# A change to a kernel

A Trainium2 kernel in raw Bass. Each change is traced through the code before it is run; then its result is given, and at the end why.

## The inputs

From the reference program:

~~~python
D_MODEL = 1024
BATCH = 1
SEQ = 512
DEPTH = 2
DEC_BATCH = 8
DEC_SEQ = 4
PAST_LEN = 1024
PAGE_SIZE = 128
N_META = 16
CHUNK = 128
M_HEADS = 4
M_DK = 128
M_DV = 128
F_HEADS = 8
F_DH = 64
R_HEADS = 4
R_DK = 128
R_DV = 128
ROPE_BASE = 10000.0
LRU_WIDTH = 512
LRU_BLOCKS = 8
LRU_BDIM = LRU_WIDTH // LRU_BLOCKS
LRU_C = 8.0
CONV_W = 4
D_FF = ((8 * D_MODEL // 3 + 255) // 256) * 256
EVEN_COLS = (M_HEADS * M_DK, M_HEADS * M_DK, M_HEADS * M_DV, M_HEADS * M_DV, M_HEADS, M_HEADS,
             F_HEADS * F_DH, F_HEADS * F_DH, F_HEADS * F_DH, F_HEADS)
ODD_COLS = (R_HEADS * R_DK, R_HEADS * R_DK, R_HEADS * R_DV, R_HEADS * R_DV, LRU_WIDTH, LRU_WIDTH)
MIX_EVEN = M_HEADS * M_DV + F_HEADS * F_DH
MIX_ODD = R_HEADS * R_DV + LRU_WIDTH
EPS = 1e-6
kernel_name = "hybrid_mlstm_fox_retnet_rglru_decode_step"
~~~

The reference program's inputs, by name, type and shape:

~~~text
x_prompt: float32 [1, 512, 1024]
x_sample: float32 [8, 4, 1024]
cache_fox_k: float32 [80, 128, 8, 64]
cache_fox_v: float32 [80, 128, 8, 64]
cache_fox_logf: float32 [80, 128, 8]
state_mlstm_C: float32 [8, 4, 128, 128]
state_mlstm_n: float32 [8, 4, 128]
state_mlstm_m: float32 [8, 4]
state_ret_S: float32 [8, 4, 128, 128]
state_lru_h: float32 [8, 512]
state_lru_conv: float32 [8, 3, 512]
page_table: int32 [8, 8]
meta_tokens: float32 [16, 1024]
w_in_even: float32 [1024, 3600]
b_mlstm_i: float32 [4]
b_mlstm_f: float32 [4]
b_fox_f: float32 [8]
w_out_even: float32 [1024, 1024]
w_in_odd: float32 [1024, 3072]
ret_ln_g: float32 [4, 128]
conv_w: float32 [4, 512]
conv_b: float32 [512]
lru_wa: float32 [8, 64, 64]
lru_ba: float32 [512]
lru_wx: float32 [8, 64, 64]
lru_bx: float32 [512]
lru_lambda: float32 [512]
w_out_odd: float32 [1024, 1024]
norm_g: float32 [2, 4, 1024]
ffn_wg: float32 [2, 1024, 2816]
ffn_wu: float32 [2, 1024, 2816]
ffn_wd: float32 [2, 2816, 1024]
~~~

## The kernel

This version passes the check below. Parts that the changes do not touch are left out, as marked.

~~~python
from contextlib import ExitStack
import numpy as np
import concourse.bass as bass
from concourse import mybir
F32 = mybir.dt.float32
F32R = mybir.dt.float32r
I32 = mybir.dt.int32
ALU = mybir.AluOpType
ACT = mybir.ActivationFunctionType
AX_X = mybir.AxisListType.X
D = 1024
KC = D // 128
META, SEQ = 16, 512
TP = META + SEQ
NB, TS = 8, 4
NS = NB * TS
T = TP + NS
HALF = T // 2
MH = 4
FH, FD = 8, 64
# ... lines 21 to 82 left out
GAMMA4 = [float(np.exp(4 * np.log1p(-np.exp2(-5.0 - h)))) for h in range(4)]
def hybrid_decoder(nc, io):
    ctx = ExitStack()
    sems = {}
    def sem(name):
        sems[name] = sems.get(name, 0) + 1
        return ctx.enter_context(nc.semaphore(f"{name}_{sems[name]}"))
# ... lines 90 to 95 left out
    V, A, G, PE = nc.vector, nc.scalar, nc.gpsimd, nc.tensor
# ... lines 97 to 99 left out
    ones = sb("ones", [128, 128])
# ... lines 101 to 109 left out
    banks = [psum[:, i * 512:(i + 1) * 512] for i in range(8)]
# ... lines 111 to 115 left out
    def head_row(heads, hd, m=128):
# ... lines 117 to 132 left out
        def _(dve):
            for s in tile_full + tile_free + hid_split + k_done:
                dve.sem_inc(s, 1)
            nc.vector.memset(eps[:, :], EPS)
# ... lines 137 to 146 left out
    def gate_up_unit(wg, wu):
        g, u_ = w_view(wg), w_view(wu)
        def src(slot, u):
            dst = ring[:, slot, 0:2 * KC * 128].rearrange("p (a k n) -> p a k n", a=2, k=KC)
            return [(dst[:, 0], g[:, :, bass.ds(u * 128, 128)]), (dst[:, 1], u_[:, :, bass.ds(u * 128, 128)])]
        return src
    def send(sp, unit, slot, u):
        for dst, src in unit(slot, u):
            sp.dma_start(dst, src).then_inc(w_full[slot], 16)
# ... lines 156 to 183 left out
    def project(unit, loads, iters, kc, x, dst, first, pieces, then=None, silu=None, beside=None, normed=False,
# ... lines 185 to 204 left out
        next_high, next_low, _ = splitters(following[0], following[1], pieces, following[2]) if following else (None,) * 3
# ... lines 206 to 213 left out
        with nc.Block() as block:
            @block.sync
            def _(sp):
                with sp.Fori(0, iters - 1) as i:
                    for slot in range(2):
                        for p in range(2):
                            sp.wait_ge(low_done[p], i * 2 + (s0 + slot + 1))
                        send(sp, unit, slot, i * 2 + (2 + slot))
                for slot in range(2):
                    for p in range(2):
                        sp.wait_ge(low_done[p], s0 + 2 * (iters - 1) + slot + 1)
                    if then is not None:
                        send(sp, then, slot, slot)
# ... lines 227 to 254 left out
            def _(act):
                def turn(i, more):
                    for q in range(4):
# ... lines 258 to 265 left out
                        nc.scalar.activation(silu[:, slot, :], silu[:, slot, :], ACT.Silu).then_inc(silu_done[slot], 1)
# ... lines 267 to 280 left out
            def _(dve):
                def turn(i, more):
                    for q in range(4):
# ... lines 284 to 298 left out
                        elif whole or p:
                            step, at = (4, first + q) if whole else (2, first + slot)
                            for half in range(2):
                                cols_ = slice(half * HALF, (half + 1) * HALF)
                                out = dst[:, bass.ds(i * step + at, 1), cols_].rearrange("p a t -> p (a t)")
# ... lines 304 to 331 left out
            def _(pool):
                if beside is not None:
                    beside(pool)
                if silu is None:
                    return
                with pool.Fori(0, iters) as i:
                    for slot in range(2):
# ... lines 339 to 341 left out
                        hh, hl = (a[:, bass.ds(i * 2 + slot, 1), :].rearrange("p a t -> p (a t)") for a in dst)
                        nc.gpsimd.tensor_copy(hh, silu[:, slot, :])
                        nc.gpsimd.drain()
                        nc.gpsimd.tensor_tensor(hl, silu[:, slot, :], hh.bitcast(F32),
                                                ALU.subtract).then_inc(hid_split[slot], 1)
    def put_pieces(stack, side="left"):
        return [place(stack, f"w_{x}", [128, 2, FC // 2 * 128], F32R, side) for x in ("high", "low")]
    def put_split(stack, name, chunks, side):
# ... lines 350 to 356 stand in the diff
        with nc.Block() as block:
            if sync is not None:
                block.sync(sync)
            @block.tensor
            def _(pe):
                for j, (ins, _) in enumerate(jobs):
                    if j >= 8:
                        pe.wait_ge(free[j % 2], n0[j % 2] + (j - 8) // 2 + 1)
                    for src, col in ins:
                        k, m = src.shape[0], src.shape[-1]
                        last = nc.tensor.matmul(banks[j % 8][0:m, col:col + k], src, ident[0:k, 0:k],
                                                start=True, stop=True, is_transpose=True)
                    last.then_inc(full[j % 2], 1)
            @block.vector
            def _(dve):
                for j in range(0, len(jobs), 2):
                    dve.wait_ge(full[0], n0[0] + j // 2 + 1)
                    jobs[j][1](lambda d, s: nc.vector.tensor_copy(d, s), banks[j % 8]).then_inc(free[0], 1)
            @block.scalar
            def _(act):
                for j in range(1, len(jobs), 2):
                    act.wait_ge(full[1], n0[1] + j // 2 + 1)
                    jobs[j][1](lambda d, s: nc.scalar.copy(d, s), banks[j % 8]).then_inc(free[1], 1)
        tr_n[0] += (len(jobs) + 1) // 2
        tr_n[1] += len(jobs) // 2
# ... lines 382 to 387 left out
    def sums_of_squares(pe, sq, chunks, ready, base, first_bank, done=None):
        for j in range(chunks):
            pe.wait_ge(ready, base + j + 1)
            for half in range(2):
                last = nc.tensor.matmul(banks[first_bank + half][:, 0:HALF], ones[:, :],
# ... lines 393 to 396 left out
    def norm(o, post, pre, sq, dst=None, upcoming=None, beside=None, pool_work=None):
        a, b = posts[0], pres[0]
        posts[0] += o is not None
        pres[0] += dst is not None
        with nc.Block() as block:
            if beside is not None:
                block.sync(beside)
            @block.scalar
            def _(act):
# ... lines 406 to 417 left out
                if dst is None:
                    return
                for k in range(KC):
                    if o is not None:
                        act.wait_ge(n_h, KC * a + k + 1)
                    nc.scalar.mul(dst[0][:, k, :], h[:, k, :], gain(*pre, k)).then_inc(n_high, 1)
                    nc.scalar.activation(sq[:, k, :], h[:, k, :], ACT.Square).then_inc(n_sq, 1)
# ... lines 425 to 431 stand in the diff
            def _(pool):
                if pool_work is not None:
                    pool_work(pool)
                if o is None:
                    return
                for k in (6, 7):
                    nc.gpsimd.tensor_tensor(sq[:, k, :], o[:, k, :], o[:, k, :], ALU.mult).then_inc(n_sqp, 1)
                for k in range(0, KC, 1 if dst is not None else 2):
                    pool.wait_ge(n_y, KC * a + k + 1)
                    nc.gpsimd.tensor_tensor(h[:, k, :], h[:, k, :], sq[:, k, :], ALU.add).then_inc(n_h, 1)
            @block.vector
            def _(dve):
                v = nc.vector
                if o is not None:
# ... lines 446 to 448 left out
                    for k in range(4):
# ... lines 450 to 452 left out
                        v.tensor_tensor(sq[:, k, :], sq[:, k, :], sq[:, k + 4, :], ALU.add).then_inc(n_pair, 1)
# ... lines 454 to 464 left out
                if dst is None:
                    v.drain()
                    for k in range(1, KC, 2):
                        v.tensor_tensor(h[:, k, :], h[:, k, :], sq[:, k, :], ALU.add)
                if dst is not None:
                    for k in range(KC):
                        dve.wait_ge(n_high, KC * b + k + 1)
                        v.scalar_tensor_tensor(out=dst[1][:, k, :], in0=h[:, k, :], scalar=gain(*pre, k),
                                               in1=dst[0][:, k, :].bitcast(F32), op0=ALU.mult, op1=ALU.subtract)
# ... lines 474 to 483 left out
    with nc.Block() as block:
        @block.sync
        def _(sp):
            sp.dma_start(ident[:, :], io["c_ident"]).then_inc(s_const, 16)
            sp.dma_start(page_ids[:, :], io["page_table"].rearrange("(a b) p -> a (b p)", a=1)).then_inc(s_const, 16)
            sp.dma_start(xt[0:META, 0, :], io["meta_tokens"]).then_inc(s_in, 16)
            sp.dma_start(xt[META:128, 0, :], xp[0:128 - META]).then_inc(s_in, 16)
            for b in range(1, SB):
                t0, n = BLK[b]
                sp.dma_start(xt[0:n, b, :], xp[t0 - META:t0 - META + n]).then_inc(s_in, 16)
            sp.dma_start(xt[0:NS, SB, :], xs).then_inc(s_in, 16)
            prefetch(sp, even_a)
            sp.wait_ge(s_in, 16 * 7)
        @block.scalar
        def _(act):
            for dst, name in ((ones, "ones"), (tri_ts, "tri_ts"), (tri_st, "tri_st"), (swap, "swap"),
                              (small, "small"), (smask, "smask")):
                act.dma_start(dst[:, :], io["c_" + name]).then_inc(s_const, 16)
            act.dma_start(dsm[:, :, :], io["c_decay_small"]).then_inc(s_const, 16)
            for r0, n, src in ((0, 64, io["norm_g"].rearrange("l n (k p) -> (l n k) p", p=128)),
                               (CONVW, 16, io["conv_w"].rearrange("j (k p) -> (j k) p", p=128)),
                               (CONVB, 4, io["conv_b"].rearrange("(k p) -> k p", p=128)),
                               (LBA, 4, io["lru_ba"].rearrange("(k p) -> k p", p=128)),
                               (LBX, 4, io["lru_bx"].rearrange("(k p) -> k p", p=128)),
                               (LLAM, 4, io["lru_lambda"].rearrange("(k p) -> k p", p=128)),
                               (LNG, 4, io["ret_ln_g"])):
                act.dma_start(params[r0:r0 + n, :], src).then_inc(s_const, 16)
            act.wait_ge(s_const, 16 * 16)
    jobs = [([(params, 0)], lambda cp, bank: cp(cols[:, :], bank[:, 0:100]))]
    for b, (t0, n) in enumerate(BLK):
        for kk in range(0, KC, 4):
            jobs.append(([(xt[0:n, b, (kk + j) * 128:(kk + j + 1) * 128], j * 128) for j in range(4)],
                         lambda cp, bank, kk=kk, t0=t0, n=n: cp(
                             h[:, kk:kk + 4, t0:t0 + n],
                             bank[:, :].rearrange("p (j t) -> p j t", j=4)[:, :, 0:n])))
    transposes(jobs)
# ... lines 520 to 522 left out
        _, pages = nc.values_load_multi_w_load_instructions(
            page_ids[0:1, bass.ds(b * PAGES, PAGES)], engines=[engine], min_val=0, max_val=NPHYS - 1)
# ... lines 525 to 527 left out
    proj = place(right, "projected", [128, 7 * 4 * T], side="right")
    pieces = put_pieces(left)
    xn = put_split(left, "normed", KC, "left")
# ... lines 531 to 550 left out
    keep = place(right, "gate_rows", [72, T], side="right")
    R, CS = keep[:, :], rstd[0:72, :]
    mrow = place(right, "m_rows", [4, 2, T], side="right")
# ... lines 554 to 559 left out
    TR = place(right, "gate_columns", [128, 6, 72], side="right")
    row_ = place(left, "gate_scratch", [128, 6, T])
# ... lines 562 to 566 left out
    def load_gate_weights(sp):
        sp.wait_ge(s_wz, 1)
        wv = w_view(io["w_in_even"])
        with nc.allow_non_contiguous_dma(reason="16 gate columns"):
            for dst, col, n in ((0, 2048, 4), (32, 2052, 4), (64, 3592, 8)):
                sp.dma_start(wg[:, :, dst:dst + n], wv[:, :, col:col + n]).then_inc(s_gw, 16)
            for dst, src in ((0, "b_mlstm_i"), (32, "b_mlstm_f"), (64, "b_fox_f")):
                n = io[src].shape[0]
                sp.dma_start(gbias[dst:dst + n, :], io[src].rearrange("(a b) -> a b", b=1)).then_inc(s_gw, 16)
# ... lines 576 to 610 left out
    def gate_logits(dve):
# ... lines 612 to 617 left out
        v.tensor_scalar(x, x, gbias[0:96, :], None, ALU.add).then_inc(s_gv, 1)
    def gates_by_vector(dve):
# ... lines 620 to 624 left out
        v.tensor_scalar(ax, ax, 1.0, None, ALU.add).then_inc(s_gv, 1)
# ... lines 626 to 674 left out
    P = proj[:, :].rearrange("p (a k t) -> p a k t", a=7, k=4)
    mq, mk, mv, mo, fq, fk, fv = (P[:, a] for a in range(7))
    project(even_a, 1, 4, KC, chunk(xn), Pt, 0, pieces, then=even_b, beside=gather_lf, normed=True,
            following=(1, KC, False), act_first=gate_weights_high, dve_first=gate_weights_low)
    project(even_b, 1, 3, KC, chunk(xn), Pt, 16, pieces, then=out_even, beside=reorder_lf, scaled=True, split=True,
            pe_first=gate_products, dve_first=gate_logits, act_last=gates_by_scalar, dve_last=gates_by_vector,
            dve_after=keep_cumulated, bank_free=(s_gv, 1))
# ... lines 682 to 690 left out
    xn, inner, states, fox_v, inner_top, tok = place_mixer()
    fox_values = fox_v[:, :, :, 0:FD]
    TK = {"mk": tok[:, 0], "mv": tok[:, 1], "fk": tok[:, 2]}
    def token_major(pairs):
        jobs = []
        for dst, src in pairs:
            for b, (t0, n) in enumerate(BLK):
                jobs.append(([(src[:, c, t0:t0 + n], c * 128) for c in range(4)],
                             lambda cp, bank, dst=dst, b=b, n=n: cp(dst[0:n, b, :], bank[0:n, :])))
        return jobs
    jobs = token_major([(TK["mk"], mk), (TK["mv"], mv), (TK["fk"], fk)])
    for b, (t0, n) in enumerate(BLK):
        jobs.append(([(fv[:, c, t0:t0 + n], c * 128) for c in range(4)],
                     lambda cp, bank, b=b, n=n: cp(fox_values[0:n, b], bank[0:n, :].rearrange("p (h d) -> p h d", d=FD))))
    for b, (t0, n) in enumerate(BLK):
        jobs.append(([(R[:, t0:t0 + n], 0)],
                     lambda cp, bank, b=b, n=n: cp(TR[0:n, b, :], bank[0:n, 0:72])))
# ... lines 708 to 753 left out
    def decayed_attention(q, k, vt, state, bufs, mlstm, decay=None, decay_s=None, lam_steps=None, beside=None,
                          between=None):
# ... lines 756 to 758 left out
        with nc.Block() as block:
            @block.tensor
            def _(pe):
# ... lines 762 to 779 left out
                for i, (hd, r, (b, t0, w)) in enumerate(ALL):
# ... lines 781 to 803 left out
                    for bb in range(NB):
                        last = nc.tensor.matmul(banks[5][:, c0 + bb * TS:c0 + (bb + 1) * TS],
                                                state[:, bb * MH + hd, :], qs[:, hd, bb * TS:(bb + 1) * TS],
                                                start=False, stop=(bb == NB - 1), skip_group_check=True)
                    last.then_inc(d_wu, 1)
            if beside is not None:
                block.gpsimd(beside)
            @block.scalar
            def _(act):
                if lam_steps is not None:
                    lam_steps(act)
                for hd in range(MH):
# ... lines 816 to 821 left out
                    if hd:
                        for r, (c0, c1) in enumerate(RANGES):
                            act.wait_ge(d_wu, w0 + 8 * (hd - 1) + (2, 8)[r])
                            nc.scalar.copy(xn[:, hd - 1, c0:c1], banks[4 + r][:, 0:c1 - c0]).then_inc(d_numc, 1)
                for r, (c0, c1) in enumerate(RANGES):
                    act.wait_ge(d_wu, w0 + 8 * (MH - 1) + (2, 8)[r])
                    nc.scalar.copy(xn[:, MH - 1, c0:c1], banks[4 + r][:, 0:c1 - c0]).then_inc(d_numc, 1)
            @block.vector
            def _(dve):
                v = nc.vector
                def exponents(hd, b):
# ... lines 833 to 837 left out
                    for lo, hi, bank, at in ((0, 256, 0, 256), (256, T, 1, -256)):
# ... lines 839 to 841 left out
                        last = v.tensor_scalar(ebuf[hd % 2][0:n, EOFF[b] + a - s0:EOFF[b] + z - s0],
                                               banks[bank][0:n, a + at:z + at], TR[0:n, b, hd:hd + 1], 0.0,
                                               ALU.add, ALU.min)
# ... lines 845 to 849 left out
                for i, (hd, r, (b, t0, w)) in enumerate(ALL):
# ... lines 851 to 861 left out
                    else:
                        dec = decay_s[0:n, hd, 0:NS] if b == SB else decay[0:n, hd, t0 - s0:t0 - s0 + w]
# ... lines 864 to 867 left out
                    if between is not None and i % 2:
                        between(dve, i // 2)
# ... lines 870 to 873 left out
    with nc.Block() as block:
        @block.tensor
        def _(pe):
            for hd in range(MH):
                nc.tensor.matmul(banks[0][:, hd * NS:(hd + 1) * NS], head_row(4, hd), winter[:, :],
                                 start=True, stop=True)
            nc.tensor.matmul(banks[1][:, 0:32], nrow, ident[0:32, 0:32], start=True, stop=True,
                             is_transpose=True)
            for hd in range(MH):
                last = nc.tensor.matmul(banks[2][:, hd * NB:(hd + 1) * NB], head_row(4, hd), dec4,
                                        start=True, stop=True)
            last.then_inc(s_prep, 1)
        @block.vector
        def _(dve):
            v = nc.vector
            dve.wait_ge(s_prep, 1)
            v.tensor_copy(nst[:, :], banks[1][:, 0:32])
            v.tensor_copy(decs[:, :], banks[2][:, 0:32])
            for hd in range(MH):
                v.tensor_tensor(qs[:, hd, :], mq[:, hd, TP:T], banks[0][:, hd * NS:(hd + 1) * NS], ALU.mult)
            v.drain()
            for hd in range(MH):
                n = nst[:, :].rearrange("p (b h) -> p b h", h=MH)[:, :, hd:hd + 1].to_broadcast([128, NB, TS])
                v.tensor_tensor(nq[:, hd, :].rearrange("p (b t) -> p b t", t=TS),
                                qs[:, hd, :].rearrange("p (b t) -> p b t", t=TS), n, ALU.mult)
        @block.sync
        def _(sp):
            store_kv(sp)
    bufs = scratch(flat(mv), flat(fv))
    decayed_attention(mq, mk, TK["mv"], Cst, bufs, True)
    s_den, s_dbc, s_dbu, s_hm, s_sig = (sem(x) for x in ("den", "den_rows", "den_rows_used", "normalised", "sigmoid"))
    den = negM
    with nc.Block() as block:
        @block.vector
        def _(dve):
# ... lines 909 to 917 left out
            for i in range(2 * MH):
                hd, (c0, c1) = i // 2, RANGES[i % 2]
                dve.wait_ge(s_dbc, i + 1)
                v.tensor_tensor(xn[:, hd, c0:c1], xn[:, hd, c0:c1], banks[i % 4][:, 0:c1 - c0],
                                ALU.mult).then_inc(s_dbu, 1)
        @block.tensor
        def _(pe):
            pe.wait_ge(s_den, 1)
            for i in range(2 * MH):
                hd, (c0, c1) = i // 2, RANGES[i % 2]
                if i >= 4:
                    pe.wait_ge(s_dbu, i - 3)
                nc.tensor.matmul(banks[i % 4][:, 0:c1 - c0], head_row(4, hd), den[:, c0:c1],
                                 start=True, stop=True).then_inc(s_dbc, 1)
        @block.scalar
        def _(act):
            for hd in range(MH):
                nc.scalar.activation(mo[:, hd, :], mo[:, hd, :], ACT.Sigmoid).then_inc(s_sig, 1)
        @block.gpsimd
        def _(pool):
            for hd in range(MH):
                pool.wait_ge(s_sig, hd + 1)
# ... lines 940 to 946 stand in the diff
        vw = [e[:, 0:5 * 129].rearrange("p (b v) -> p b v", b=5) for e in ebuf]
        vm = [e[0:NS, 0:1024].rearrange("p (b v) -> p b v", b=NB) for e in vmbuf]
        own = smask[:, 32:40]
        with nc.Block() as block:
            @block.vector
            def _(dve):
                v = nc.vector
                def sources(hd):
                    for b in range(SB):
                        n = BLK[b][1]
                        v.tensor_scalar(vw[hd % 2][0:n, b, 0:128], vt[0:n, b, hd * 128:(hd + 1) * 128],
                                        weight(n, b, hd), None, ALU.mult)
                        v.tensor_copy(vw[hd % 2][0:n, b, 128:129], weight(n, b, hd))
                    mw = mwbuf[:, hd % 2, :]
                    v.tensor_scalar(mw, own, weight(NS, SB, hd), None, ALU.mult)
                    v.drain()
                    for b in range(NB):
                        last = v.tensor_scalar(vm[hd % 2][:, b, :], vt[0:NS, SB, hd * 128:(hd + 1) * 128],
# ... lines 965 to 967 left out
                for hd in range(MH):
# ... lines 969 to 973 left out
                    d = decay(hd)
                    for b in range(NB):
                        s = state[:, b * MH + hd, :]
                        v.scalar_tensor_tensor(out=s, in0=s, scalar=d if isinstance(d, float) else d[:, b:b + 1],
                                               in1=banks[4 * p + 1 + b // 4][:, (b % 4) * 128:(b % 4 + 1) * 128],
                                               op0=ALU.mult, op1=ALU.add)
                    if normaliser:
                        n = nst[:, :].rearrange("p (b h) -> p b h", h=MH)[:, :, hd]
# ... lines 982 to 987 stand in the diff
                for hd in range(MH):
                    p = hd % 2
                    if between is not None:
                        between(pe, 2 * hd)
                    pe.wait_ge(u_v, u0 + hd + 1)
                    for b in range(SB):
                        n = BLK[b][1]
                        nc.tensor.matmul(banks[4 * p][:, 0:nv], kt[0:n, b, hd * 128:(hd + 1) * 128],
                                         vw[p][0:n, b, 0:nv], start=(b == 0), stop=(b == SB - 1))
                    ks = kt[0:NS, SB, hd * 128:(hd + 1) * 128]
# ... lines 998 to 1001 left out
                    if normaliser:
                        last = nc.tensor.matmul(banks[4 * p + 3][:, 0:NB], ks, mwbuf[:, p, :], start=True, stop=True)
                    last.then_inc(u_u, 1)
                    if between is not None:
                        between(pe, 2 * hd + 1)
            for name, work in beside.items():
# ... lines 1008 to 1010 left out
    state_update(TK["mk"], TK["mv"], Cst, lambda n, b, hd: TR[0:n, b, 32 + hd:33 + hd],
                 lambda hd: decs_b[:, hd, :], True, bufs)
    s_st, s_nt, s_nr = sem("state_stored"), sem("norm_rows"), sem("norm_rows_copied")
    with nc.Block() as block:
        @block.tensor
        def _(pe):
            nc.tensor.matmul(banks[0][0:32, 0:128], nst[:, :], ident[:, :], start=True, stop=True, is_transpose=True)
            nc.tensor.matmul(banks[1][0:4, 0:128], cp[:, :, 128], ident[:, :], start=True, stop=True,
                             is_transpose=True).then_inc(s_nt, 1)
        @block.vector
        def _(dve):
            dve.wait_ge(s_nt, 1)
            nc.vector.tensor_copy(nrows[0:32, 0, :], banks[0][0:32, 0:128])
            nc.vector.tensor_copy(nrows[0:4, 1, :], banks[1][0:4, 0:128]).then_inc(s_nr, 1)
        @block.sync
        def _(sp):
            for b in range(NB):
                sp.dma_start(io["s_mlstm_C"][b].rearrange("h k v -> k h v"),
                             Cst[:, b * MH:(b + 1) * MH, :]).then_inc(s_st, 16)
            sp.dma_start(io["p_mlstm_C"][0].rearrange("h k v -> k h v"), cp[:, :, 0:128]).then_inc(s_st, 16)
            sp.wait_ge(s_nr, 1)
            sp.dma_start(io["s_mlstm_n"].rearrange("b h k -> (b h) k"), nrows[0:32, 0, :]).then_inc(s_st, 16)
            sp.dma_start(io["p_mlstm_n"][0], nrows[0:4, 1, :]).then_inc(s_st, 16)
            sp.wait_ge(s_st, 16 * 11)
            sp.wait_ge(s_kv, 16 * 14)
# ... lines 1036 to 1066 left out
    with nc.Block() as block:
        @block.scalar
        def _(act):
            nc.scalar.copy(idr[:, :], ident[:, :])
            nc.scalar.copy(trir[:, :], tri_ts[:, :])
            act.wait_ge(s_f8, 1)
            nc.scalar.copy(rows_h[:, :], fox_rows[:, :]).then_inc(s_fh, 1)
            for c in range(4):
                nc.scalar.copy(qh[:, c, :], fq[:, c, 0:TP]).then_inc(s_qk, 1)
            act.wait_ge(s_mn, 1)
            nc.scalar.copy(rows_h[:, :], fox_rows[:, :])
        @block.gpsimd
        def _(pool):
            nc.gpsimd.memset(fox_v[:, :, :, FD:], 0.0)
            nc.gpsimd.drain()
            for h_ in range(FH):
                nc.gpsimd.memset(fox_v[:, :, h_, FD + h_:FD + h_ + 1], 1.0)
        @block.tensor
        def _(pe):
# ... lines 1086 to 1091 left out
            for n, (i, c, e) in enumerate(UNITS):
# ... lines 1093 to 1099 left out
                for s0, s1 in [(0, min(512, t0 + r))] + ([(512, TP)] if i == SB - 1 else []):
                    out, diag = psum[0:r, at + s0:at + s1], s1 > t0
                    nc.tensor.matmul(out, qh[p, c, t0:t0 + r], kh[p, c, s0:s1], start=True, stop=False)
                    own = idr[0:FH, 2 * c + e:2 * c + e + 1].to_broadcast([FH, r])
# ... lines 1104 to 1136 left out
        def _(sp):
            sp.dma_start(lf_new, CS[64:72, TP:T]).then_inc(s_ln, 16)
            sp.wait_ge(s_ln, 16)
# ... lines 1140 to 1147 left out
    with nc.Block() as block:
# ... lines 1149 to 1189 left out
        def _(act):
            for i, (hd, r, (b, t0, w)) in enumerate(FALL):
                n = BLK[b][1]
                act.wait_ge(s_fs, i + 1)
                if i >= 4:
                    act.wait_ge(s_fp, i - 3)
                nc.scalar.activation(pt[i % 4][0:n, 0:w], banks[2 + i % 2][0:n, 0:w], ACT.Exp,
                                     bias=fcol[0:n, b, hd:hd + 1], scale=FOX_SCALE).then_inc(s_fx, 1)
        @block.vector
        def _(dve):
            v = nc.vector
            v.memset(rden[:, :], 0.0)
            for hd in range(FH):
                e = hd % 2
                for r, (c0, c1) in enumerate(FR):
                    dve.wait_ge(s_fp, per_head * hd + (2, per_head)[r])
                    bank = banks[4 + 2 * e + r]
                    v.tensor_copy(xn[64 * e:64 * e + 64, 4 + hd // 2, c0:c1], bank[0:FD, 0:c1 - c0])
                    v.drain()
                    v.tensor_tensor(rden[:, c0:c1], rden[:, c0:c1], bank[FD:VW, 0:c1 - c0], ALU.add).then_inc(s_fo, 1)
# ... lines 1210 to 1217 left out
        def _(sp):
            load_k(sp, 0)
            load_v(sp, 0)
            load_v(sp, 1)
    fox.close()
    vpage[2] = place(decode, "v_pages", [128, PAGES * 512])
    S = place(decode, "past_probs", [128, PAST + TS])[:, :]
# ... lines 1225 to 1229 left out
    s_F, s_q0, s_q, s_sc = sem("F_loaded"), sem("q_zeroed"), sem("q_spread"), sem("past_scores")
# ... lines 1231 to 1233 left out
    for g in range(2):
        with nc.Block() as block:
            @block.sync
            def _(sp):
                with sp.Fori(1, 4) as b4:
                    load_k(sp, b4 + 4 * g)
                load_v(sp, 2 + 4 * g)
            @block.gpsimd
            def _(pool):
                nc.gpsimd.memset(proj[:, 8192:8192 + 512], 0.0).then_inc(s_q0, 1)
                for b4 in range(4):
                    b = 4 * g + b4
                    pool.dma_start(Frow[32 * b4:32 * b4 + 32, 0:PAST],
                                   lf_past[b].unsqueeze(1).to_broadcast([FH, TS, PAST])).then_inc(s_F, 16)
                    pool.dma_start(Frow[32 * b4:32 * b4 + 32, PAST:PAST + TS],
                                   lf_new[:, b * TS:(b + 1) * TS].unsqueeze(1).to_broadcast([FH, TS, TS])).then_inc(s_F, 16)
            @block.tensor
            def _(pe):
# ... lines 1252 to 1258 left out
                for j in range(4 * PAGES):
# ... lines 1260 to 1268 left out
                    if j == 0:
                        pe.wait_ge(s_q, g + 1)
# ... lines 1271 to 1288 left out
            def _(dve):
# ... lines 1290 to 1296 left out
                last.then_inc(s_q, 1)
# ... lines 1298 to 1305 left out
            def _(act):
                kt_copy(act, lambda d, s: nc.scalar.copy(d, s), 1)
# ... lines 1308 to 1340 left out
            def _(act):
                act.wait_ge(s_m2, g + 1)
                nc.scalar.activation(S, S, ACT.Exp, bias=st[:, 1:2], scale=1.0, accum_out=st[:, 2:3]).then_inc(s_x2, 1)
# ... lines 1344 to 1370 left out
            def _(sp):
                if g == 0:
                    load_k(sp, 4)
                load_v(sp, 4 * g + 3)
                if g == 0:
                    load_v(sp, 4)
                    load_v(sp, 5)
# ... lines 1378 to 1381 left out
    def close_layer(layer, units):
# ... lines 1383 to 1390 left out
        high, low, _ = splitters(1, KC, pieces)
        with nc.Block() as block:
            @block.scalar
            def _(act):
                for k in range(KC):
                    nc.scalar.copy(x[0][:, k, :], xn[:, k, :]).then_inc(s_mh, 1)
                    if k == 2:
                        high(act, 0, 0, 0)
                high(act, 0, 0, 1)
# ... lines 1400 to 1403 left out
            def _(dve):
                for k in (0, 2, 3, 5, 6):
                    split_x(dve, nc.vector, k)
                for p in range(2):
                    low(dve, 0, 0, p)
            @block.gpsimd
            def _(pool):
                for k in (1, 4, 7):
                    split_x(pool, nc.gpsimd, k)
# ... lines 1413 to 1415 left out
        o = place(inner_, "projected_out", [128, KC, T])
        squares = place(inner_, "squares", [128, KC, T])
# ... lines 1418 to 1423 left out
        project(up[layer], 2, FC // 2, KC, chunk(x), hid, 0, pieces, then=down[layer],
                silu=place(silu, "silu", [128, 2, T]), normed=True, following=(1, FC, False))
        silu.close()
        above.close()
        ffn_out = place(right, "ffn_out", [128, KC, T], side="right")
# ... lines 1429 to 1433 left out
    xn = put_split(left, "normed", KC, "left")
    with ExitStack() as scratch_:
        norm(ffn_out, (0, 3), (1, 0), place(scratch_, "squares", [128, KC, T]), xn, splitters(1, KC, pieces))
    right.close()
    right = ExitStack()
    proj = place(right, "projected", [128, 7 * 4 * T], side="right")
# ... lines 1440 to 1442 left out
    rope = proj[:, 6 * 4 * T:6 * 4 * T + 2 * T].rearrange("p (a t) -> p a t", a=2)
    Pt = proj[:, :].rearrange("p (k t) -> p k t", k=28)
    P = proj[:, :].rearrange("p (a k t) -> p a k t", a=7, k=4)
    project(odd, 1, 6, KC, chunk(xn), Pt, 0, pieces, then=out_odd, normed=True)
    rq, rk, rv, rg, lx, lgate = (P[:, a] for a in range(6))
    left.close()
    left = ExitStack()
    xn, inner, states, spare, inner_top, tok = place_mixer()
    tokf = tok[:, :, :, :].rearrange("p a b c -> p (a b c)")
    TK = {"mk": tok[:, 0], "mv": tok[:, 1]}
    Cst = states[:, :].rearrange("p (s v) -> p s v", v=128)
    sparef = spare[:, :, :, :].rearrange("p b h n -> p (b h n)")
    xc = place(right, "convolved", [128, 4, T], side="right")
    lru_s = place(right, "lru_samples", [128, 256], side="right")
    us = lru_s[:, 0:224].rearrange("p (c b u) -> p c b u", c=4, b=NB)
    h0 = lru_s[:, 224:256]
    conv_in, h0_in = sparef[0:24, 2816:3328], sparef[0:32, 3328:3456]
    wab = proj[:, 6 * 4 * T + 2 * T:6 * 4 * T + 2 * T + 1024].rearrange("p (a c j) -> p a c j", a=2, c=4)
# ... lines 1461 to 1464 left out
    rtmp = [tokf[:, T * i:T * (i + 1)] for i in range(2)]
    RX = [a[:, hd, :] for a in (rq, rk) for hd in range(MH)]
    with nc.Block() as block:
# ... lines 1468 to 1485 left out
        def _(act):
            nc.scalar.mul(rk[:, :, :], rk[:, :, :], QK_SCALE).then_inc(s_ks, 1)
        @block.tensor
        def _(pe):
            for i, x in enumerate(RX):
                if i == MH:
                    pe.wait_ge(s_ks, 1)
                if i >= 4:
                    pe.wait_ge(s_xs, i - 3)
                for half in range(2):
                    last = nc.tensor.matmul(banks[2 * (i % 4) + half][:, 0:HALF], swap[:, :],
                                            x[:, half * HALF:(half + 1) * HALF], start=True, stop=True)
                last.then_inc(s_sw, 1)
        @block.gpsimd
        def _(pool):
            nc.gpsimd.memset(wab[:, :, :, :], 0.0).then_inc(s_lz, 1)
            for i, x in enumerate(RX):
                pool.wait_ge(s_sw, i + 1)
                if i == 0:
                    pool.wait_ge(s_rope, 16)
                nc.gpsimd.tensor_tensor(x, x, rope[:, 0, :], ALU.mult).then_inc(s_xc, 1)
        @block.vector
        def _(dve):
            for i, x in enumerate(RX):
# ... lines 1510 to 1520 left out
                nc.vector.tensor_tensor(x, x, rtmp[i % 2], ALU.add)
            for hd in range(MH):
                nc.vector.tensor_tensor(qs[:, hd, :], rq[:, hd, TP:T], dsm[:, hd, NS:2 * NS], ALU.mult)
    jobs = token_major([(TK["mk"], rk), (TK["mv"], rv)])
    jobs += [([(conv_in[:, c * 128:(c + 1) * 128], 0)],
              lambda cp_, bank, c=c: cp_(us[:, c, :, 0:3], bank[:, 0:24].rearrange("p (b j) -> p b j", j=3)))
             for c in range(4)]
    jobs.append(([(h0_in, 0)], lambda cp_, bank: cp_(h0, bank[:, 0:32])))
    transposes(jobs)
    s_us, s_gl, s_gs, s_lm, s_ln2, s_th, s_a, s_q, s_r = (sem(x) for x in (
        "new_inputs", "gate_logits", "gates", "lambda_by_scalar", "lambda_by_gpsimd", "tanh_done", "decay_done", "one_minus_a2",
        "root_done"))
    ga = tokf[:, 6144:6144 + 4 * T].rearrange("p (c t) -> p c t", c=4)
    gi = sparef[:, 1216:1216 + 4 * T].rearrange("p (c t) -> p c t", c=4)
    gt = rq
    a2 = [flat(rv)[:, 700:700 + T], flat(rv)[:, 1300:1300 + T]] + [proj[:, 6 * 4 * T + T * i:6 * 4 * T + T * (i + 1)]
                                                                  for i in range(2)]
    def lambda_by_scalar(act):
        nc.scalar.activation(lam[:, 0, :], cols[:, LLAM:LLAM + 4], ACT.Abs)
        nc.scalar.drain()
# ... lines 1541 to 1546 stand in the diff
        g.tensor_scalar(lam[:, 1, :], lam[:, 1, :], 1.0, None, ALU.add).then_inc(s_ln2, 1)
        g.tensor_scalar(lam[:, 2, :], cols[:, LLAM:LLAM + 4], -1.0, 0.0, ALU.mult, ALU.max)
        g.drain()
        pool.wait_ge(s_lm, 2)
        g.tensor_tensor(lam[:, 1, :], lam[:, 1, :], lam[:, 2, :], ALU.add)
        g.drain()
        g.tensor_scalar(lam[:, 2, :], lam[:, 1, :], 8.0, None, ALU.mult)
        g.tensor_scalar(lam[:, 3, :], lam[:, 1, :], -8.0, None, ALU.mult)
        g.tensor_scalar(lam[:, 0, :], lam[:, 1, :], -16.0, None, ALU.mult)
        for c in range(4):
            g.tensor_copy(us[:, c, :, 3:7], lx[:, c, TP:T].rearrange("p (b t) -> p b t", t=TS)).then_inc(s_us, 1)
    def convolution(dve, i):
# ... lines 1559 to 1563 left out
        new, old = xc[:, c, TP:T].rearrange("p (b t) -> p b t", t=TS), us[:, c, :, j:j + 4]
        if j == 3:
            v.tensor_scalar(xc[:, c, 0:TP], lx[:, c, 0:TP], w, bias, ALU.mult, ALU.add)
            v.tensor_scalar(new, old, w, bias, ALU.mult, ALU.add)
            return
        v.drain()
        v.scalar_tensor_tensor(out=xc[:, c, d:TP], in0=lx[:, c, 0:TP - d], scalar=w, in1=xc[:, c, d:TP],
                               op0=ALU.mult, op1=ALU.add)
        v.scalar_tensor_tensor(out=new, in0=old, scalar=w, in1=new, op0=ALU.mult, op1=ALU.add)
# ... lines 1573 to 1580 left out
    def lru_gates(pe, at):
        for i in ((0, 1, 2, 3), (4, 5), (6,), (7,), (), (), (), ())[at]:
            lru_gate(pe, i)
    def lru_by_scalar(act):
        for i in range(8):
# ... lines 1586 to 1588 left out
            for half in range(2):
                last = nc.scalar.activation((ga, gi)[a][:, c, half * HALF:(half + 1) * HALF],
# ... lines 1591 to 1593 left out
        for c in range(4):
            nc.scalar.activation(gt[:, c, :], ga[:, c, :], ACT.Tanh, scale=lam[:, 2, c:c + 1])
        nc.scalar.drain()
        for c in range(4):
            nc.scalar.activation(a2[c], ga[:, c, :], ACT.Exp, scale=lam[:, 0, c:c + 1]).then_inc(s_a, 1)
        nc.scalar.drain()
        for c in range(4):
            nc.scalar.activation(ga[:, c, :], ga[:, c, :], ACT.Exp, scale=lam[:, 3, c:c + 1])
        for c in range(4):
            act.wait_ge(s_q, c + 1)
            nc.scalar.activation(gt[:, c, :], gt[:, c, :], ACT.Sqrt)
    def lru_by_gpsimd(pool):
        g = nc.gpsimd
# ... lines 1607 to 1644 stand in the diff
            for b in range(NB):
                sp.dma_start(io["s_ret_S"][b].rearrange("h k v -> k h v"),
                             Cst[:, b * MH:(b + 1) * MH, :]).then_inc(s_rs, 16)
            sp.dma_start(io["p_ret_S"][0].rearrange("h k v -> k h v"), cp[:, :, 0:128]).then_inc(s_rs, 16)
            sp.wait_ge(s_rs, 16 * 9)
        @block.tensor
        def _(pe):
            def variance(hd):
                pe.wait_ge(s_sq, hd + 1)
# ... lines 1654 to 1658 left out
            for hd in range(MH):
                if hd >= 2:
                    pe.wait_ge(s_hc, hd - 1)
                for half in range(2):
                    last = nc.tensor.matmul(banks[2 * (hd % 2) + half][:, 0:HALF], ones[:, :],
                                            xn[:, hd, half * HALF:(half + 1) * HALF], start=True, stop=True)
                last.then_inc(s_mu, 1)
                if hd:
                    variance(hd - 1)
            variance(MH - 1).then_inc(s_var, 1)
            pe.wait_ge(s_sd, 1)
            for hd in range(MH):
                if hd >= 2:
                    pe.wait_ge(s_hn, hd - 1)
# ... lines 1673 to 1675 left out
                last.then_inc(s_bc, 1)
        @block.vector
        def _(dve):
            v = nc.vector
            for hd in range(MH):
                dve.wait_ge(s_mu, hd + 1)
                for half in range(2):
                    c = slice(half * HALF, (half + 1) * HALF)
# ... lines 1684 to 1698 stand in the diff
                    c = slice(half * HALF, (half + 1) * HALF)
# ... lines 1700 to 1706 stand in the diff
                v.tensor_copy(fin[:, 1, c * NB:(c + 1) * NB], hs[:, c, TP:T].rearrange("p (b t) -> p b t", t=TS)[:, :, TS - 1])
                v.tensor_copy(fin2[:, c, 0:3], lx[:, c, TP - 3:TP])
                v.tensor_copy(fin2[:, c, 3:27].rearrange("p (b j) -> p b j", j=3), us[:, c, :, 4:7])
        @block.scalar
        def _(act):
            for hd in range(MH):
                act.wait_ge(s_hc, hd + 1)
# ... lines 1714 to 1748 stand in the diff
        norm(ffn_out, (1, 3), None, place(scratch_, "squares", [128, KC, T]))
    right.close()
    yt = place(left, "tokens_out", [128, 6, D])
    jobs = []
    for b, (t0, n) in enumerate(BLK):
        for kk in range(0, KC, 4):
            jobs.append(([(h[:, kk + j, t0:t0 + n], j * 128) for j in range(4)],
                         lambda cp_, bank, kk=kk, b=b, n=n: cp_(yt[0:n, b, kk * 128:(kk + 4) * 128], bank[0:n, :])))
    s_y = sem("y_stored")
    yn = list(tr_n)
    def store_y(sp):
        yp = io["y_prompt"][0]
        for b, (t0, n) in enumerate(BLK):
            for e in range(2):
                sp.wait_ge(tr_free[e], yn[e] + b + 1)
# ... lines 1764 to 1769 left out
    transposes(jobs, store_y)
    left.close()
    ctx.close()
_OUTS = [("y_prompt", (1, SEQ, D)), ("y_sample", (NB, TS, D)),
         ("p_fox_k", (1, TP, FH, FD)), ("p_fox_v", (1, TP, FH, FD)), ("p_fox_logf", (1, TP, FH)),
         ("s_fox_k", (NB, TS, FH, FD)), ("s_fox_v", (NB, TS, FH, FD)), ("s_fox_logf", (NB, TS, FH)),
# ... lines 1776 to 1778 left out
         ("p_lru_h", (1, LW)), ("s_lru_h", (NB, LW)), ("p_lru_conv", (1, 3, LW)), ("s_lru_conv", (NB, 3, LW))]
def kernel(**inputs):
# ... lines 1781 to 1783 left out
    arrays, io = {}, {}
    for name, a in list(inputs.items()) + [("c_" + k, v) for k, v in constants().items()]:
        a = np.ascontiguousarray(a)
        arrays["in_" + name] = a
        io[name] = nc.dram_tensor("in_" + name, a.shape, mybir.dt.from_np(a.dtype), kind="ExternalInput").ap()
    for name, shape in _OUTS:
        io[name] = nc.dram_tensor("out_" + name, shape, F32, kind="ExternalOutput").ap()
# ... lines 1791 to 1793 left out
~~~

## The check

Each version is built for the chip and then run in the instruction-level simulator with its race detector on. The run must end, and the outputs must be finite and agree with the reference within bounds. A version can fail by a data race, a semaphore race, a deadlock, NaN or inf, wrong values, a read of memory that it has not written, or a refusal by the build. The simulator fills memory that was never written with NaN and refuses most reads of bytes that still belong to an earlier tile.

## Change 1, to the kernel above

~~~diff
--- before.py
+++ after.py
@@ -350,7 +350,8 @@
         return [place(stack, f"{name}_{x}", [128, chunks, T], F32R, side) for x in ("high", "low")]
     def warm(bank, times=4):
         for _ in range(times):
-            nc.tensor.matmul(banks[bank], ones[:, :], h[:, 0, 0:512], start=True, stop=True)
+            nc.tensor.matmul(banks[bank], ones[:, :], ones[:, :].unsqueeze(1).to_broadcast([128, 4, 128]), start=True,
+                             stop=True)
     tr_full, tr_free, tr_n = [sem("tr_full_v"), sem("tr_full_a")], [sem("tr_free_v"), sem("tr_free_a")], [0, 0]
     def transposes(jobs, sync=None):
         full, free, n0 = tr_full, tr_free, list(tr_n)
@@ -425,7 +426,10 @@
             @block.tensor
             def _(pe):
                 if o is not None:
+                    warm(6, 4)
                     sums_of_squares(pe, sq, 4, n_pair, 4 * a, 0, n_sum)
+                    if dst is not None:
+                        warm(4, 8)
                 if dst is not None:
                     sums_of_squares(pe, sq, KC, n_sq, KC * b, 6)
             @block.gpsimd
@@ -940,7 +944,7 @@
                 pool.wait_ge(s_dbu, 2 * hd + 2)
                 nc.gpsimd.tensor_tensor(xn[:, hd, :], xn[:, hd, :], mo[:, hd, :], ALU.mult)
     u_v, u_u = sem("weighted_v"), sem("updates")
-    def state_update(kt, vt, state, weight, decay, normaliser, bufs, between=None, beside={}):
+    def state_update(kt, vt, state, weight, decay, normaliser, bufs, between=None, beside={}, after=None):
         u0 = 0 if normaliser else MH
         ebuf, _ = bufs
         nv = 129 if normaliser else 128
@@ -982,6 +986,8 @@
                         v.tensor_tensor(n, n, d, ALU.mult)
                         v.drain()
                         v.tensor_tensor(n, n, banks[4 * p + 3][:, 0:NB], ALU.add)
+                if after is not None:
+                    after(dve)
             @block.tensor
             def _(pe):
                 warm(6)
@@ -1541,6 +1547,8 @@
         nc.scalar.activation(lam[:, 1, :], lam[:, 0, :], ACT.Exp, scale=-1.0).then_inc(s_lm, 1)
         act.wait_ge(s_ln2, 1)
         nc.scalar.activation(lam[:, 1, :], lam[:, 1, :], ACT.Ln).then_inc(s_lm, 1)
+        nc.scalar.activation(rg[:, :, :], rg[:, :, :], ACT.Silu)
+        nc.scalar.activation(lgate[:, :, :], lgate[:, :, :], ACT.Gelu_apprx_tanh)
     def lambda_by_gpsimd(pool):
         g = nc.gpsimd
         pool.wait_ge(s_lm, 1)
@@ -1607,38 +1615,39 @@
         for c in range(4):
             pool.wait_ge(s_gs, 2 * c + 2)
             g.tensor_tensor(gi[:, c, :], gi[:, c, :], xc[:, c, :], ALU.mult)
+    def one_minus_a2(dve):
         for c in range(4):
-            pool.wait_ge(s_a, c + 1)
-            g.tensor_scalar(a2[c], a2[c], 1.0, None, ALU.add)
-            g.drain()
-            g.tensor_tensor(gt[:, c, :], a2[c], gt[:, c, :], ALU.mult).then_inc(s_q, 1)
+            dve.wait_ge(s_a, c + 1)
+            nc.vector.scalar_tensor_tensor(out=gt[:, c, :], in0=a2[c], scalar=1.0, in1=gt[:, c, :],
+                                           op0=ALU.add, op1=ALU.mult).then_inc(s_q, 1)
     bufs = scratch(flat(rv), sparef)
     decayed_attention(rq, rk, TK["mv"], Cst, bufs, False, dtab, dsm[:, :, 0:NS],
                       lambda_by_scalar, lambda_by_gpsimd, convolution)
     vmbuf = [flat(rk)[0:NS, 0:1024], flat(rk)[0:NS, 1024:2048]]
     state_update(TK["mk"], TK["mv"], Cst, lambda n, b, hd: dsm[0:n, hd, 2 * NS + b:2 * NS + b + 1],
-                 lambda hd: GAMMA4[hd], False, bufs, lru_gates, {"scalar": lru_by_scalar, "gpsimd": lru_by_gpsimd})
-    s_mu, s_hc, s_sq, s_var, s_iv, s_sd, s_bc, s_hn, s_sg = (sem(x) for x in (
-        "head_sum", "centred", "head_sq", "head_var", "inv_var_rows", "rstd_rows", "rstd_bc", "head_normed", "silu_gate"))
-    s_rs, s_h, s_ge = sem("ret_stored"), sem("recurrence"), sem("gelu_done")
+                 lambda hd: GAMMA4[hd], False, bufs, lru_gates, {"scalar": lru_by_scalar, "gpsimd": lru_by_gpsimd},
+                 one_minus_a2)
+    s_mu, s_hc, s_sq, s_var, s_iv, s_sd, s_bc, s_hn = (sem(x) for x in (
+        "head_sum", "centred", "head_sq", "head_var", "inv_var_rows", "rstd_rows", "rstd_bc", "head_normed"))
+    s_rs, s_h = sem("ret_stored"), sem("recurrence")
     hs = tokf[:, 0:4 * T].rearrange("p (c t) -> p c t", c=4)
     fin2 = flat(rv)[:, 1400:1400 + 4 * 27].rearrange("p (c n) -> p c n", c=4)
     vrow = rstd[0:4, :]
     sqh = [flat(rk)[:, T * i:T * (i + 1)] for i in range(4)]
+    def recurrence_inputs(v):
+        for c in range(4):
+            v.tensor_tensor(gi[:, c, :], gi[:, c, :], gt[:, c, :], ALU.mult)
+        v.drain()
+        a_, b_, h_ = (t[:, :, TP:T].rearrange("p c (b t) -> p c b t", t=TS) for t in (ga, gi, hs))
+        prev = h0.rearrange("p (b k) -> p k b", k=4)
+        for t in range(TS):
+            v.tensor_tensor(h_[:, :, :, t], a_[:, :, :, t], prev, ALU.mult)
+            v.drain()
+            v.tensor_tensor(h_[:, :, :, t], h_[:, :, :, t], b_[:, :, :, t], ALU.add)
+            v.drain()
+            prev = h_[:, :, :, t]
     def recurrence(v, c):
-        v.tensor_tensor(gi[:, c, :], gi[:, c, :], gt[:, c, :], ALU.mult)
-        v.drain()
-        v.tensor_tensor_scan(hs[:, c, 0:TP], ga[:, c, 0:TP], gi[:, c, 0:TP], 0.0, ALU.mult, ALU.add)
-        a_, b_, h_ = (t[:, c, TP:T].rearrange("p (b t) -> p b t", t=TS) for t in (ga, gi, hs))
-        prev = h0.rearrange("p (b k) -> p b k", k=4)[:, :, c]
-        for t in range(TS):
-            v.tensor_tensor(h_[:, :, t], a_[:, :, t], prev, ALU.mult)
-            v.drain()
-            last = v.tensor_tensor(h_[:, :, t], h_[:, :, t], b_[:, :, t], ALU.add)
-            if t + 1 < TS:
-                v.drain()
-            prev = h_[:, :, t]
-        last.then_inc(s_h, 1)
+        v.tensor_tensor_scan(hs[:, c, 0:TP], ga[:, c, 0:TP], gi[:, c, 0:TP], 0.0, ALU.mult, ALU.add).then_inc(s_h, 1)
     with nc.Block() as block:
         @block.sync
         def _(sp):
@@ -1684,15 +1693,15 @@
                     last = v.scalar_tensor_tensor(out=xn[:, hd, c], in0=banks[2 * (hd % 2) + half][:, 0:HALF],
                                                   scalar=-1.0 / 128, in1=xn[:, hd, c], op0=ALU.mult, op1=ALU.add)
                 last.then_inc(s_hc, 1)
-            recurrence(v, 0)
-            recurrence(v, 1)
+            recurrence_inputs(v)
             dve.wait_ge(s_var, 1)
             for half in range(2):
                 v.tensor_scalar(vrow[:, half * HALF:(half + 1) * HALF], banks[4 + half][0:4, 0:HALF],
                                 1.0 / 128, EPS, ALU.mult, ALU.add)
             v.drain()
             v.reciprocal(vrow, vrow).then_inc(s_iv, 1)
-            recurrence(v, 2)
+            for c in range(4):
+                recurrence(v, c)
             for hd in range(MH):
                 dve.wait_ge(s_bc, hd + 1)
                 for half in range(2):
@@ -1700,7 +1709,6 @@
                     last = v.scalar_tensor_tensor(out=xn[:, hd, c], in0=xn[:, hd, c], scalar=cols[:, LNG + hd:LNG + hd + 1],
                                                   in1=banks[2 * (hd % 2) + half][:, 0:HALF], op0=ALU.mult, op1=ALU.mult)
                 last.then_inc(s_hn, 1)
-            recurrence(v, 3)
             v.drain()
             v.tensor_copy(fin[:, 0, 0:4], hs[:, :, TP - 1])
             for c in range(4):
@@ -1714,35 +1722,32 @@
                 nc.scalar.activation(sqh[hd], xn[:, hd, :], ACT.Square).then_inc(s_sq, 1)
             act.wait_ge(s_iv, 1)
             nc.scalar.activation(vrow, vrow, ACT.Sqrt).then_inc(s_sd, 1)
-            nc.scalar.activation(rg[:, :, :], rg[:, :, :], ACT.Silu).then_inc(s_sg, 1)
-            nc.scalar.activation(lgate[:, :, :], lgate[:, :, :], ACT.Gelu_apprx_tanh).then_inc(s_ge, 1)
         @block.gpsimd
         def _(pool):
-            pool.wait_ge(s_sg, 1)
+            for c in range(4):
+                pool.wait_ge(s_h, c + 1)
+                nc.gpsimd.tensor_tensor(xn[:, 4 + c, :], hs[:, c, :], lgate[:, c, :], ALU.mult)
             for hd in range(MH):
                 pool.wait_ge(s_hn, hd + 1)
                 nc.gpsimd.tensor_tensor(xn[:, hd, :], xn[:, hd, :], rg[:, hd, :], ALU.mult)
-            pool.wait_ge(s_ge, 1)
-            for c in range(4):
-                pool.wait_ge(s_h, c + 1)
-                nc.gpsimd.tensor_tensor(xn[:, 4 + c, :], hs[:, c, :], lgate[:, c, :], ALU.mult)
     orow = flat(rv)[0:32, 0:2 * 128]
     crow = [flat(rv)[0:24, 256 + 512 * i:256 + 512 * (i + 1)] for i in range(2)]
     jobs = [([(fin[:, 0, 0:4], 0)], lambda cp_, bank: cp_(orow[0:4, 0:128], bank[0:4, 0:128])),
             ([(fin[:, 1, :], 0)], lambda cp_, bank: cp_(orow[0:32, 128:256], bank[0:32, 0:128])),
             ([(fin2[:, c, 0:3], c * 128) for c in range(4)], lambda cp_, bank: cp_(crow[0][0:3, :], bank[0:3, :])),
             ([(fin2[:, c, 3:27], c * 128) for c in range(4)], lambda cp_, bank: cp_(crow[1][0:24, :], bank[0:24, :]))]
-    transposes(jobs)
     s_lo = sem("lru_stored")
-    with nc.Block() as block:
-        @block.sync
-        def _(sp):
-            sp.dma_start(io["p_lru_h"].rearrange("b (k p) -> (b k) p", p=128), orow[0:4, 0:128]).then_inc(s_lo, 16)
-            for c in range(4):
-                sp.dma_start(io["s_lru_h"][:, c * 128:(c + 1) * 128], orow[c * NB:(c + 1) * NB, 128:256]).then_inc(s_lo, 16)
-            sp.dma_start(io["p_lru_conv"][0], crow[0][0:3, :]).then_inc(s_lo, 16)
-            sp.dma_start(io["s_lru_conv"].rearrange("b j n -> (b j) n"), crow[1][0:24, :]).then_inc(s_lo, 16)
-            sp.wait_ge(s_lo, 16 * 7)
+    before = list(tr_n)
+    def store_lru(sp):
+        for e in range(2):
+            sp.wait_ge(tr_free[e], before[e] + 2)
+        sp.dma_start(io["p_lru_h"].rearrange("b (k p) -> (b k) p", p=128), orow[0:4, 0:128]).then_inc(s_lo, 16)
+        for c in range(4):
+            sp.dma_start(io["s_lru_h"][:, c * 128:(c + 1) * 128], orow[c * NB:(c + 1) * NB, 128:256]).then_inc(s_lo, 16)
+        sp.dma_start(io["p_lru_conv"][0], crow[0][0:3, :]).then_inc(s_lo, 16)
+        sp.dma_start(io["s_lru_conv"].rearrange("b j n -> (b j) n"), crow[1][0:24, :]).then_inc(s_lo, 16)
+        sp.wait_ge(s_lo, 16 * 7)
+    transposes(jobs, store_lru)
     inner_top.close()
     close_layer(1, (out_odd, None))
     with ExitStack() as scratch_:
~~~

### Trace

1. The hunks in order.
- a. `warm`: the moving operand changes from `h[:, 0, 0:512]` to a broadcast of `ones`, shape [128, 4, 128].
- b. `norm`, tensor stream: adds `warm(6, 4)` before the first `sums_of_squares` and `warm(4, 8)` after it; banks 6 and 4.
- c. `state_update` gains `after`, called at the end of the vector stream.
- d. `lambda_by_scalar` gains Silu on `rg` and Gelu on `lgate`, with no increments.
- e. The `a2`/`gt` step moves from GpSimd to VectorE as `one_minus_a2`; semaphores `s_a`, `s_q`.
- f. `s_sg` and `s_ge` go; `recurrence` splits into `recurrence_inputs` and a scan that increments `s_h`; buffers `gi`, `gt`, `ga`, `hs`, `h0`.
- g. Last mixer block: vector calls reordered, two activations removed, GpSimd loops swapped.
- h. The LRU stores move into the `transposes` block as `store_lru`; `tr_free`, `s_lo`.

2. Hunk a. `ones` is [128, 128], loaded under `s_const`. `unsqueeze(1).to_broadcast([128, 4, 128])` gives steps [row, 128], [0, 4], [1, 128]: dim 0 steps one row and the later steps stay inside the row. The count is 4 × 128 = 512 columns, one fp32 bank, equal to `banks[bank]`. Both operands are SBUF and the same dtype. The matmul builder's own shape test on a 3-D moving operand against a 2-D output is not printed. Reading `ones` instead of `h` removes any meeting with GpSimd's writes to `h[:, k, :]` inside `norm`.

3. Hunk b, bank 6. Can `warm(6, 4)` meet another engine in bank 6? It has no wait, so it runs at the start of the block. The kernel passes data between blocks without semaphores (`transposes(jobs)` reads `xt` and `params` with none), so readers from earlier blocks are done. Inside the block, banks 6 and 7 are filled by `sums_of_squares(pe, sq, KC, n_sq, KC * b, 6)`, later on the same queue. The Trainium skill, TensorE: Matmul & The Clock Gate, states that matmuls start and end in program order, so the warm writes land first. A reader of those sums has to come after them. The `start` flag of the sum matmul is in lines 393 to 396, left out.

4. Hunk b, bank 4. `warm(4, 8)` follows the sums into banks 0 and 1 (`first_bank` 0, halves 0 and 1), and overlaps whoever reads those after `n_sum`. Those are different banks from 4. The printed lines of `norm` name banks 0, 1, 6, 7 only; lines 406 to 417, 446 to 464 and 474 to 483 are left out. In the last call, `norm(ffn_out, (1, 3), None, ...)`, `dst` is None: only `warm(6, 4)` runs and bank 6 gets no sums. No printed line reads bank 4 there.

5. Hunk d. `rg`, `lgate` are `P[:, 3]` and `P[:, 5]`, written by `project(odd, ...)` several blocks earlier. With T = 560 a chunk is 2240 elements: `rg` is 6720 to 8960, `lgate` 11200 to 13440. Does anything else in the `decayed_attention` block touch them? It uses `rq` (0 to 2240), `rk` (2240 to 4480), scratch in `flat(rv)` (4480 to 6720) and `sparef`, and `convolution` reads `lx` (8960 to 11200). `a2[2]`, `a2[3]`, `rope` and `wab` begin at 13440. All are disjoint. `dtab` is placed in lines left out. The readers, GpSimd in the last mixer block, are two block ends later, which replaces `s_sg` and `s_ge`.

6. Hunk d, neighbours on ScalarE. Before: `Ln` on `lam[:, 1, :]`, whose increment of `s_lm` stays on it. After: the head loop copying into `xn`. No shared bytes. GpSimd's `wait_ge(s_lm, 2)` is met before the long activations, so the extra work only delays the copies.

7. Hunks c and e, counts. ScalarE raises `s_a` to 1, 2, 3, 4 after a `drain` that follows the four Tanh writes of `gt`. For c = 0 VectorE waits `s_a` ≥ 1, reads `a2[0]` and `gt[:, 0]`, writes `gt[:, 0]`, `s_q` = 1; ScalarE waits `s_q` ≥ 1 and takes the Sqrt. For c = 2 the values are 3; for c = 3 they are 4. Each semaphore has one producing engine. The value (a2 + 1) × gt equals the old two steps. `a2` itself no longer holds a2 + 1, and no printed line reads it afterwards.

8. Can the new wait close a cycle? `after(dve)` stands after the whole head loop. `s_a` needs ScalarE's eight gate activations, which need `lru_gates` on TensorE at positions 0 to 3, that is heads 0 and 1; those need only `u_v` from VectorE's head loop. TensorE never waits on `s_q`. ScalarE's `s_q` waits come after all four `s_a` increments. The chain ends.

9. VectorE neighbours of `one_minus_a2`. `gt` is `rq`, which `state_update` does not otherwise use in printed lines. `a2[0]` and `a2[1]` are `flat(rv)` 700 to 1860; ScalarE's writes there are unchanged, and VectorE only reads them after `s_a`. GpSimd now does `gi *= xc` alone, finished by the block end.

10. Hunk f. `recurrence_inputs` multiplies four disjoint `gi[:, c]`, then drains. The views are [128, 4, 8, 4]; slice t is [128, 4, 8]. `h0` has 32 columns ordered (b k); "p k b" gives [128, 4, 8] with element (c, b) at column 4b + c, the same as the old `[:, :, c]`. t = 0 reads `h0`; t = 1 reads slice 0 after a drain; t = 3 ends with a drain. All operands start at partition 0. `hs` is `tokf` 0 to 2240, `ga` is 6144 to 8384; `TK["mk"]` under `hs` was last read in the previous block.

11. `s_h`. The scan writes `hs[:, c, 0:528]` and raises `s_h` to c + 1. GpSimd reads `hs[:, c, :]`, columns 528 to 560 included. Those were written in `recurrence_inputs` and drained before any scan issued, so `s_h` ≥ 1 covers them. The scan's `gi` read follows the same drains.

12. Hunk g. VectorE order: centring, inputs, wait `s_var`, reciprocal (`s_iv`), four scans, waits on `s_bc`. The scans share nothing with `vrow`. GpSimd waits `s_h` 1 to 4, then `s_hn` 1 to 4, the order in which VectorE raises them, and no printed line waits on GpSimd. It writes `xn[:, 4 + c]` while the others use `xn[:, 0:4]`. The `v.drain()` before the `fin` copies remains.

13. Hunk h. Four jobs: 0 and 2 on VectorE, 1 and 3 on ScalarE, so each `tr_free` rises by 2. `before` is taken before `transposes` updates `tr_n`, so `before[e] + 2` is the final count, reached only when both copies of that engine are complete. `orow` (columns 0 to 256) and `crow` (256 to 1280) stay below `fin2` at 1400. Stores: 1 + 4 + 1 + 1 = 7, matching `16 * 7`. Line 1530 rebinds neither `tr_free` nor `tr_n`.

14. Weighing. No step reached a fault in the printed lines. The riskiest new accesses are the unguarded `warm(4, 8)`, clear because printed `norm` code uses banks 0, 1, 6, 7, and GpSimd's read of `hs[:, c, 528:560]`, closed by the last `v.drain()` of `recurrence_inputs` ahead of `.then_inc(s_h, 1)`. A refusal of the broadcast operand is the remaining doubt. The forecast is a pass.

Verdict before the run: it passes the check (chance of passing: 77 in 100).

### Result

The version passed the check.

## Why change 1 passed

A near version failed with a data race:

~~~text
RaceCondition: Single-core race (core 0)
WRITE(h_1) without proper synchronization with prior op READ(h_1) which is PE instruction #2986, but this WRITE is only synchronized with PE instructions through #2978.
Prior Instruction I-6380 :  PE Matmult out=[dt.float32@psum_set+2048:[[4096, 128], [1, 512]]] in=[dt.float32@h_1_set:[[4480, 128], [1, 512]], dt.float32@ones_1_set:[[128, 128], [1, 128]]] start_tensor_calc=True stop_tensor_calc=True tile_size=(128, 128) tile_position=(0, 0) 
[cut]
~~~

From that version to this one:

~~~diff
--- before.py
+++ after.py
@@ -351,5 +351,6 @@
     def warm(bank, times=4):
         for _ in range(times):
-            nc.tensor.matmul(banks[bank], ones[:, :], h[:, 0, 0:512], start=True, stop=True)
+            nc.tensor.matmul(banks[bank], ones[:, :], ones[:, :].unsqueeze(1).to_broadcast([128, 4, 128]), start=True,
+                             stop=True)
     tr_full, tr_free, tr_n = [sem("tr_full_v"), sem("tr_full_a")], [sem("tr_free_v"), sem("tr_free_a")], [0, 0]
     def transposes(jobs, sync=None):
~~~

The weakest place is the pair of new calls in `norm`, `warm(6, 4)` and `warm(4, 8)`, which carry no wait and no increment of their own. The rule comes from the message: a write must be synchronized with every earlier read of the same bytes by another engine.

In the near version `warm` read `h[:, 0, 0:512]`. The message shows this read as PE instruction #2986, with 512 columns of `h_1`, output at `+2048` = 4 × 512, bank 4. The gap from #2978 to #2986 is 8, the count in `warm(4, 8)`.

The writer is cut from the message. It is likely GpSimd's `tensor_tensor(h[:, k, :], h[:, k, :], sq[:, k, :], ALU.add)` at k = 0. It waits on `n_y`, which likely traces back to `n_sum`, raised by the last matmul of `sums_of_squares`. That chain covers `warm(6, 4)`, issued before it, but not the eight matmuls after it.

The line that keeps it right is the new moving operand, `ones[:, :].unsqueeze(1).to_broadcast([128, 4, 128])`: 4 × 128 = 512 columns of a constant that no printed line writes after its load. In the kernel before the change the printed `warm(6)` reads `h` in `state_update`, where no printed line writes `h`. On a chip: not run.

The trace in hindsight. Step 2 decided it: "removes any meeting with GpSimd's writes to `h[:, k, :]`" is the pair the near version's message likely names.

Step 14 then credits the bank for clearing `warm(4, 8)`; the near version's race there was on the moving operand.

Step 13 holds: counted from the markers, line 1530 is the printed `s_us, s_gl, ...` assignment, which rebinds neither `tr_free` nor `tr_n`. False in detail: step 5 says `a2[2]`, `a2[3]`, `rope` and `wab` "begin at 13440"; `a2[3]` begins at 14000 and `wab` at 14560, and the conclusion stands, as all lie at or above the end of `lgate`. Step 4 lists lines "446 to 464" as left out, but lines 449 and 453 are printed; neither names a bank.

Steps 3, 4, 5 (`dtab`) and 8 (`lru_gate`) rested on left-out lines. Step 3 inferred that block ends order the engines. The pass settles, for the build and simulator only, the broadcast operand, banks 4 and 6, and that block-end order.

To carry over. When matmuls with no wait or increment are added to keep TensorE busy inside a block, check their SBUF operands as well as their PSUM bank: any matmul issued after the last increment must read only bytes that no other engine writes in that block, unless a wait orders that write before the matmul.
